# A change to a kernel

A Trainium2 kernel in Tile. Each change is traced through the code before it is run; then its result is given, and at the end why.

## The inputs

From the reference program:

~~~python
D_MODEL = 1024
BATCH = 1
SEQ = 128
DEPTH = 1
DEC_BATCH = 1
DEC_SEQ = 512
PAST_LEN = 128
GRID_W = 64
N_HEADS = 8
N_KV_HEADS = 2
HEAD_DIM = 128
KV_REP = N_HEADS // N_KV_HEADS
ATTN_W = N_HEADS * HEAD_DIM
KV_W = N_KV_HEADS * HEAD_DIM
ROPE_THETA = 10000.0
Q_BLOCK = 128
CONV_W = D_MODEL
CONV_K = 3
D_INNER = 2 * D_MODEL
SSD_HEADDIM = 64
N_SSD_HEADS = D_INNER // SSD_HEADDIM
N_SSD_GROUPS = 8
SSD_HPG = N_SSD_HEADS // N_SSD_GROUPS
D_STATE = 128
SSD_CONV_DIM = D_INNER + 2 * N_SSD_GROUPS * D_STATE
CHUNK = 128
D_FF = -(-8 * D_MODEL // 768) * 256
N_BRANCH = 3
IN_SIZES = (ATTN_W, KV_W, KV_W, CONV_W, CONV_W, CONV_W, D_INNER, SSD_CONV_DIM, 2 * N_SSD_HEADS, N_BRANCH * D_MODEL)
IN_DIM = sum(IN_SIZES)
EPS = 1e-6
kernel_name = 'hybrid_gated_attn_conv_ssd_diffusion_step'
_drawn_inputs = setup_inputs
def setup_inputs(seed: int = 0) -> dict:
    key = jax.random.key(seed)
    ks = iter(jax.random.split(key, 40))
    f32 = jnp.float32
    def nrm(shape, scale):
        return jax.random.normal(next(ks), shape, f32) * scale
    dt0 = jnp.exp(jax.random.uniform(next(ks), (DEPTH, 2, N_SSD_HEADS), f32, np.log(1e-3), np.log(1e-1)))
    return {
        'x_prompt': nrm((BATCH, SEQ, D_MODEL), 1.0),
        'x_sample': nrm((DEC_BATCH, DEC_SEQ, D_MODEL), 1.0),
        'c': nrm((DEC_BATCH, D_MODEL), 1.0),
        'cache_k': nrm((DEC_BATCH, DEPTH, PAST_LEN, N_KV_HEADS, HEAD_DIM), 1.0),
        'cache_v': nrm((DEC_BATCH, DEPTH, PAST_LEN, N_KV_HEADS, HEAD_DIM), 1.0),
        'state_ssd': nrm((DEC_BATCH, DEPTH, 2, N_SSD_HEADS, SSD_HEADDIM, D_STATE), 0.1),
        'c_ctx': nrm((D_MODEL,), 1.0),
        'ada_w': nrm((DEPTH, D_MODEL, 6 * D_MODEL), 0.5 * D_MODEL ** -0.5),
        'ada_b': nrm((DEPTH, 6 * D_MODEL), 0.02),
        'norm1_g': 1.0 + nrm((DEPTH, D_MODEL), 0.02),
        'norm2_g': 1.0 + nrm((DEPTH, D_MODEL), 0.02),
        'w_in': nrm((DEPTH, D_MODEL, IN_DIM), D_MODEL ** -0.5),
        'q_norm_g': 1.0 + nrm((DEPTH, HEAD_DIM), 0.02),
        'k_norm_g': 1.0 + nrm((DEPTH, HEAD_DIM), 0.02),
        'w_attn_o': nrm((DEPTH, ATTN_W, D_MODEL), ATTN_W ** -0.5),
        'conv_w': nrm((DEPTH, CONV_K, CONV_W), CONV_K ** -0.5),
        'w_conv_o': nrm((DEPTH, CONV_W, D_MODEL), CONV_W ** -0.5),
        'ssd_conv_w': nrm((DEPTH, CONV_K, SSD_CONV_DIM), CONV_K ** -0.5),
        'ssd_conv_b': nrm((DEPTH, SSD_CONV_DIM), 0.02),
        'ssd_dt_bias': dt0 + jnp.log(-jnp.expm1(-dt0)),
        'ssd_a_log': jnp.log(jax.random.uniform(next(ks), (DEPTH, 2, N_SSD_HEADS), f32, 1.0, 16.0)),
        'ssd_d': 1.0 + nrm((DEPTH, N_SSD_HEADS), 0.1),
        'ssd_norm_g': 1.0 + nrm((DEPTH, D_INNER), 0.02),
        'w_ssd_o': nrm((DEPTH, D_INNER, D_MODEL), D_INNER ** -0.5),
        'w_merge': nrm((DEPTH, D_MODEL, D_MODEL), D_MODEL ** -0.5),
        'ffn_w1': nrm((DEPTH, D_MODEL, 2 * D_FF), D_MODEL ** -0.5),
        'ffn_w2': nrm((DEPTH, D_FF, D_MODEL), D_FF ** -0.5),
    }
def setup_inputs(seed=0):
    import zlib
    import numpy as np
    out = dict(_drawn_inputs(seed))
    spreads = {}
    factors = {'cache_k': 8.0,
     'cache_v': 8.0,
     'state_ssd': 3.678,
     'norm2_g': 8.0,
     'q_norm_g': 8.0,
     'k_norm_g': 8.123,
     'ssd_d': 8.0,
     'ssd_norm_g': 21.422}
    for name, (base, spread) in spreads.items():
        noise = np.random.default_rng([zlib.crc32(name.encode()), seed]).standard_normal(out[name].shape)
        drawn = base * np.exp(spread * noise) if base else spread * noise
        out[name] = __import__('jax').numpy.asarray(drawn.astype(out[name].dtype))
    for name, factor in factors.items():
        out[name] = (out[name] * factor).astype(out[name].dtype)
    return out
~~~

## The kernel

This version passes the check below. Parts that the changes do not touch are left out, as marked.

~~~python
from contextlib import ExitStack, contextmanager
import numpy as np
import concourse.bass as bass
import concourse.tile as tile
from concourse import mybir
from concourse._compat import with_exitstack
F32 = mybir.dt.float32
F32R = mybir.dt.float32r
AF = mybir.ActivationFunctionType
ALU = mybir.AluOpType
AX = mybir.AxisListType
P = 128
D = 1024
KB = D // P
NLAT = 512
NCTX = 128
T = NLAT + NCTX
NT = T // P
HT = T // 2
NHEAD = 8
NKV = 2
HD = 128
NG = 8
HPG = 4
HP = 64
NS = 128
GW = HPG * HP
DFF = 2816
EPS = 1e-6
SCALE = HD ** -0.5
SEGS = ((0, NLAT), (NLAT, NCTX))
PIECES = ((0, 0, HT, 0), (1, HT, NLAT - HT, 0), (1, NLAT, NCTX, 1))
FF_PARTS = ((0, 1), (2, 3), (4, 5), (6, 7), (8, 9), (10,))
ADA_SPLIT = (1, 2)
C_ID, C_U, C_L, C_ONE, C_MF, C_MB = (i * P for i in range(6))
C_COS = 6 * P
C_SIN = C_COS + 4 * P
C_END = C_SIN + 4 * P
def f32(t):
    return t.bitcast(F32)
class Op:
    def __init__(self, hi, lo):
        self.hi, self.lo = hi, lo
    def __getitem__(self, i):
        return Op(self.hi[i], self.lo[i])
class Weights:
    def __init__(self, tiles):
        self.tiles = tiles
    def __getitem__(self, i):
        return self.tiles[i[1] // 4][i[0], i[1] % 4, i[2]]
class Quarters(Weights):
    def __getitem__(self, i):
        return self.tiles[i[1] // 4][i[0], i[2].start // P, i[1] % 4]
class PsumPool:
    def __init__(self, pool, n_acc):
        self.pool, self.n_acc = pool, n_acc
        self.tile = pool.tile
@with_exitstack
def layer_kernel(
    ctx: ExitStack,
    tc: tile.TileContext,
    consts, xF, cF, crows, cols, ada1, ada2, rows, w_dt, w_k, w_v, w_q, w_cv, w_x, w_bc, w_z,
    w_gt, w_ao, w_co, w_so, w_mg, w_f1, w_f2, cacheKT, cacheV, state,
    outF, new_k, new_v, new_s,
):
    nc = tc.nc
    pe, act, dve, pool = nc.tensor, nc.scalar, nc.vector, nc.gpsimd
    mult, add, sub = ALU.mult, ALU.add, ALU.subtract
    uid = [0]
    def nm(s):
        uid[0] += 1
        return f"{s}_{uid[0]}"
    const = ctx.enter_context(tc.tile_pool(name="const", bufs=1))
    hpool = ctx.enter_context(tc.tile_pool(name="hpool", bufs=2 * KB))
    wp = ctx.enter_context(tc.tile_pool(name="wp", bufs=2))
    fs = ctx.enter_context(tc.tile_pool(name="fs", bufs=8))
    dr = ctx.enter_context(tc.tile_pool(name="dr", bufs=1, space=bass.MemoryType.DRAM))
    def slot(p=None, tag="s", dt=F32, bufs=None):
        kw = {} if bufs is None else {"bufs": bufs}
        return (p or fs).tile([P, T], dt, tag=tag, name=nm(tag), **kw)
    cst = const.tile([P, C_COS], F32, name="cst")
    ident = cst[:, C_ID:C_ID + P]
    tri_f = cst[:, C_U:C_U + P]
    tri_b = cst[:, C_L:C_L + P]
    ones = cst[:, C_ONE:C_ONE + P]
    masks = cst[:, C_MF:C_MB + P].rearrange("p (d i) -> p d i", d=2)
    par = const.tile([P, cols.shape[1]], F32, name="par")
# ... lines 88 to 92 left out
    rws = const.tile([P, rows.shape[0]], F32, name="rws")
    gq, gk = rws[:, 0:128], rws[:, 128:256]
    dtb, alog, dskip = rws[:, 256:320], rws[:, 320:384], rws[:, 384:416]
    half = const.tile([P, 16], F32, name="half")
    dve.memset(half, -0.5)
    mod1 = const.tile([P, KB, 2, 2], F32, name="mod1")
    mod2 = const.tile([P, 32, 2], F32, name="mod2")
    A1 = const.tile([P, KB, 2], F32, name="A1")
    A2 = const.tile([P, KB, 2], F32, name="A2")
    ssq = const.tile([P, NT, NG], F32, name="ssq")
    D_o = dr.tile([NHEAD, P, T], F32, name="D_o")
    D_c = dr.tile([KB, P, T], F32, name="D_c")
    D_y = dr.tile([16, P, T], F32, name="D_y")
    D_a = dr.tile([64, T], F32, name="D_a")
    D_g = dr.tile([3 * KB, P, T], F32, name="D_g")
    psums = []
    def acc():
        return psums[-1].tile([P, 2, 512], F32, tag="acc", name=nm("acc"), bufs=psums[-1].n_acc)
    def mx():
        return psums[-1].tile([P, 512], F32, tag="mx", name=nm("mx"), bufs=8 - 2 * psums[-1].n_acc)
    @contextmanager
    def psum(n_acc):
        with tc.tile_pool(name=nm("psum"), bufs=2, space=bass.MemoryType.PSUM) as p:
            psums.append(PsumPool(p, n_acc))
            yield
            psums.pop()
    def split(hi_t, lo_t, src, scale=None):
        if scale is None:
            act.copy(hi_t, src)
            dve.tensor_tensor(lo_t, src, f32(hi_t), op=sub)
        else:
            act.mul(hi_t, src, scale)
            dve.scalar_tensor_tensor(lo_t, src, scale, f32(hi_t), op0=mult, op1=sub)
        return Op(hi_t, lo_t)
    def wtiles(shape):
        out = []
        for tag in ("wh", "wl"):
            t = wp.tile([P, 1024], F32R, tag=tag, name=nm(tag), bufs=4)
            n = int(np.prod(shape))
            names = " ".join("abc"[:len(shape)])
            out.append(t[:, :n].rearrange(f"p ({names}) -> p {names}", **dict(zip("abc", shape))))
        return Op(*out)
    def wraw(src, a, b, n=256):
        t = wp.tile([P, 4, 256], F32, tag="wr", name=nm("wr"), bufs=3)
        nc.sync.dma_start(t[:, :b - a, :n], src[:, a:b])
        return t[:, :b - a, :n]
    def wload(src, k=KB, n=256, urgent=True):
        out = []
        for a in range(0, k, 4):
            b = min(a + 4, k)
            raw, w = wraw(src, a, b, n), wtiles((b - a, n))
            with ExitStack() as pr:
                if urgent:
                    pr.enter_context(tc.high_priority())
                split(w.hi, w.lo, raw)
            out.append(w)
        return Weights(out)
    def qraw(src, a):
        t = wp.tile([P, 2, 4, P], F32, tag="wr", name=nm("wr"), bufs=3)
        nc.sync.dma_start(t, src[:, a])
        return t
    def qload(src):
        out = []
        for a in range(2):
            raw, w = qraw(src, a), wtiles((2, 4, P))
            with tc.high_priority():
                split(w.hi, w.lo, raw)
            out.append(w)
        return Quarters(out)
    def sload(src, sp):
        r0, r1 = qraw(src, 0), qraw(src, 1)
        s31, s24 = (sp.tile([P, 2, 4, P], F32, tag="ws", name=nm("ws"), bufs=2) for _ in range(2))
        w = [wtiles((2, 4, P)) for _ in range(4)]
        with tc.high_priority():
# ... lines 167 to 169 left out
            pool.tensor_tensor(s24[:, 1], s24[:, 0], r1[:, 0], op=add)
            split(w[0].hi[:, 0], w[0].lo[:, 0], r0[:, 0])
            split(w[0].hi[:, 1], w[0].lo[:, 1], s24[:, 0])
            split(w[1].hi, w[1].lo, s31)
            split(w[2].hi, w[2].lo, r1)
            split(w[3].hi[:, 0], w[3].lo[:, 0], s24[:, 1])
        return w
    def sunit(src, forms, uv, sp):
        w = sload(src, sp)
        a, b, c, d = (mx()[:, :HT] for _ in range(4))
        u, v = uv[:, 0], uv[:, 1]
        def product(out, q, form, more=False):
            for i in range(KB // 2):
                l, x = w[q // 2][:, q % 2, i], forms[form][i]
                for j, (y, z) in enumerate(((l.hi, x.hi), (l.hi, x.lo), (l.lo, x.hi))):
                    pe.matmul(out, y, z, start=not more and i == 0 and j == 0, stop=i == KB // 2 - 1 and j == 2,
                              skip_group_check=True)
        def quarters(g):
            product(a, 0, "B11")
            urgently(act.copy, u, a)
            product(b, 1, "T2")
            urgently(dve.tensor_tensor, u, u, b, op=sub)
# ... lines 192 to 194 left out
            urgently(dve.tensor_tensor, g[:, 3], v, d, op=sub)
            product(a, 4, "B21", True)
            product(c, 5, "T4", True)
            urgently(dve.tensor_tensor, g[:, 2], c, u, op=sub)
            product(d, 6, "B22", True)
            urgently(dve.tensor_tensor, g[:, 1], u, d, op=add)
            return a
        return quarters
    def half_op(p, tag, bufs=None):
        t = slot(p, tag, F32R, bufs)
        return Op(t[:, :HT], t[:, HT:])
    def sum_forms(forms, quarter, new, blocks=range(KB // 2), scratch=()):
        scratch = list(scratch)
        for n in ("T1", "T2", "T3", "T4"):
            forms.setdefault(n, [None] * 4)
        for i in blocks:
            b11, b12, b21, b22 = (quarter(n, i) for n in ("B11", "B12", "B21", "B22"))
            t12, t34 = v2(scratch.pop(0) if scratch else slot()), v2(slot())
            dve.tensor_tensor(t12[:, 0], b11, b12, op=sub)
            dve.tensor_tensor(t12[:, 1], t12[:, 0], b22, op=add)
            dve.tensor_tensor(t34[:, 0], b12, b22, op=sub)
            dve.tensor_tensor(t34[:, 1], b21, t12[:, 1], op=sub)
            for n, t in (("T1", t12[:, 0]), ("T2", t12[:, 1]), ("T3", t34[:, 0]), ("T4", t34[:, 1])):
                forms[n][i] = new()
                split(forms[n][i].hi, forms[n][i].lo, t)
    def mm3(out, l, r, start, stop):
        pe.matmul(out, l.hi, r.hi, start=start, stop=False)
        pe.matmul(out, l.hi, r.lo, start=False, stop=False)
        pe.matmul(out, l.lo, r.hi, start=False, stop=stop)
    def bank(ps, e):
        return ps[e][:, :HT] if isinstance(ps, tuple) else ps[:, e, :HT]
    def fblock(ps, w, m, b, k, halves=(0, 1), first=True, last=True, start=0):
        for i in range(start, k):
            l = w[:, i, m * P:(m + 1) * P]
            for j, (x, y) in enumerate(((l.hi, b[i].hi), (l.hi, b[i].lo), (l.lo, b[i].hi))):
                for e in halves:
                    pe.matmul(bank(ps, e), x, y[:, e * HT:(e + 1) * HT], start=first and i == 0 and j == 0,
                              stop=last and i == k - 1 and j == 2)
    def fparts(ps, w, m, n=4):
        s = KB // n
        for a in range(0, KB, s):
            fblock(ps, w, m, h, a + s, first=a == 0, last=a + s == KB, start=a)
            if a + s < KB:
                yield
    def flat(ps):
        return ps.rearrange("p a b -> p (a b)")[:, :T]
    def hv(ps):
        return ps[:, :, :HT]
    def v2(t):
        return t.rearrange("p (a b) -> p a b", a=2)
    def tblock(out, b, blk, w, n=256):
        for i in range(KB):
            mm3(out, b[i][:, blk * P:(blk + 1) * P], w[:, i, :n], i == 0, i == KB - 1)
    def rms_scale(dst, src, n, tmp_pool):
        t = tmp_pool.tile(list(src.shape), F32, tag="rms", name=nm("rms"))
        dve.tensor_scalar(t, src, 1.0 / n, EPS, op0=mult, op1=add)
        pool.tensor_tensor(dst, t, half[:src.shape[0], :src.shape[1]], op=ALU.pow)
    def rowcast(rs, parts, tmp):
        pr = acc()
        lo, hi = parts[0][0], parts[-1][0] + parts[-1][1]
        for a, n, c in parts:
            pe.matmul(flat(pr)[:, a - lo:a - lo + n], rs[:n, c:c + 1].to_broadcast([n, P]), ident[:n, :n], start=True, stop=True)
        rr = slot(tmp)
        dve.tensor_copy(rr[:, lo:hi], flat(pr)[:, :hi - lo])
        return rr
    def rstd(sq, parts, tp):
        st = acc()
        rs = tp.tile([P, len(parts)], F32, tag="rs", name=nm("rs"))
        sv = st[:, 0, :len(parts)]
        if any(n < P for _, n, _ in parts):
            dve.memset(sv, 0.0)
        for a, n, c in parts:
            pe.matmul(sv[:n, c:c + 1], sq[:, a:a + n], ones[:, 0:1], start=True, stop=True)
        rms_scale(rs, sv, D, tp)
        return rs
    def rstd_row(sq, parts, tp, tmp):
        return rowcast(rstd(sq, parts, tp), parts, tmp)
    TOKBLKS = [(t * P, P, t) for t in range(NT)]
    h = [Op(slot(hpool, "h", F32R), slot(hpool, "h", F32R)) for _ in range(KB)]
    GATES = [(br, mt) for br in range(3) for mt in range(4)]
    EARLY, PLAIN, SPARE = GATES[0], GATES[1:2], GATES[5:]
    normed = ExitStack()
    hf_pool = normed.enter_context(tc.tile_pool(name="normed", bufs=KB))
    hf = [slot(hf_pool, "hf") for _ in range(KB)]
    with tc.tile_pool(name="start", bufs=10) as sp, psum(2):
        cf = sp.tile([P, KB, 2], F32, name="cf", bufs=1)
        nc.sync.dma_start(cf, cF)
        aws = {}
        def modulation_load(k):
            aws[k] = sp.tile([P, KB, 256], F32, tag="aw", name=nm("aw"), bufs=4)
            nc.sync.dma_start(aws[k], ada1[k])
        xs = [slot(sp) for _ in range(KB)]
        for k in range(KB):
            nc.sync.dma_start(xs[k], xF[:, k, :])
            if k == 1:
                modulation_load(0)
        nc.sync.dma_start(cst, consts[:, :C_COS])
        nc.sync.dma_start(par, cols)
        modulation_load(1)
        modulation_load(2)
        th = sp.tile([P, KB, 2], F32, name="cth", bufs=1)
        act.activation(th, cf, AF.Tanh, scale=0.5)
        dve.scalar_tensor_tensor(cf, th, 1.0, cf, op0=add, op1=mult)
        dve.tensor_scalar(cf, cf, 0.5, None, op0=mult)
        cr4 = sp.tile([P, KB, 4], F32R, name="cr4", bufs=1)
        split(cr4[:, :, :2], cr4[:, :, 2:], cf)
        sq = slot(sp, "sq", bufs=3)
        act.activation(sq, xs[0], AF.Square)
        for k in range(1, KB):
            q = slot(sp, "sq", bufs=3)
            act.activation(q, xs[k], AF.Square)
            dve.tensor_tensor(sq, sq, q, op=add)
        comb = sp.tile([4, 2], F32, name="comb", bufs=1)
        dve.tensor_tensor(comb, ident[:4, :2], ident[:4, 2:4], op=add)
        rows1 = {}
        def modulation_split(k):
            aw = aws[k]
            ah = sp.tile([P, KB, 256], F32R, tag="ah", name=nm("ah"), bufs=1)
            al = sp.tile([P, KB, 256], F32R, tag="al", name=nm("al"), bufs=1)
            for i in range(0, KB, 4):
                split(ah[:, i:i + 4], al[:, i:i + 4], aw[:, i:i + 4])
            aws[k] = Op(ah, al)
        def modulation(k):
            pm, w = mx(), aws.pop(k)
            n = 4 if k in ADA_SPLIT else 2
            for i in range(KB):
                if k in ADA_SPLIT:
                    pe.matmul(pm[:n, :256], cr4[:, i, :], w.hi[:, i, :], start=i == 0, stop=False)
                    pe.matmul(pm[:n, :256], cr4[:, i, :], w.lo[:, i, :], start=False, stop=i == KB - 1)
                else:
                    pe.matmul(pm[:n, :256], cf[:, i, :], w[:, i, :], start=i == 0, stop=i == KB - 1)
            rows1[k] = sp.tile([P, 256], F32, tag="ms", name=nm("ms"), bufs=4)
            act.copy(rows1[k][:n, :], pm[:n, :256])
        def modulated(k):
            pt = mx()
            n = 4 if k in ADA_SPLIT else 2
            for e in range(2):
                pe.matmul(pt[:, 2 * e:2 * e + 2], rows1[k][:n, e * P:(e + 1) * P], comb[:n, :], start=True, stop=True)
            dve.tensor_tensor(mod1[:, k], pt[:, :4].rearrange("p (e s) -> p e s", s=2),
                              pv_["ab"][:, k:16:8].unsqueeze(2).to_broadcast([P, 2, 2]), op=add)
            dve.tensor_scalar(A1[:, k], mod1[:, k, 1], 1.0, pv_["n1"][:, k:k + 1], op0=add, op1=mult)
            dve.tensor_tensor(xs[k], xs[k], rr, op=mult)
            (a, n), (c, m) = SEGS
            act.activation(hf[k][:, a:a + n], xs[k][:, a:a + n], AF.Identity, scale=A1[:, k, 0:1], bias=mod1[:, k, 0, 0:1])
            dve.tensor_scalar(hf[k][:, c:c + m], xs[k][:, c:c + m], A1[:, k, 1:2], mod1[:, k, 0, 1:2], op0=mult, op1=add)
            split(h[k].hi, h[k].lo, hf[k])
        modulation(0)
        rs = rstd(sq, TOKBLKS, sp)
        for k in ADA_SPLIT:
            modulation_split(k)
            modulation(k)
        we = qload(w_gt[EARLY])
        for k in range(3, KB):
            modulation_load(k)
        rr = rowcast(rs, TOKBLKS, sp)
        modulation(3)
        early = [acc() for _ in range(2)]
        for k in range(KB):
            modulated(k)
            if k + 4 < KB:
                modulation(k + 4)
            for m in range(2):
                fblock(early[m], we, m, h, k + 1, first=k == 0, last=k == KB - 1, start=k)
        for m in range(2):
            g = slot()
            act.activation(v2(g), hv(early[m]), AF.Tanh, scale=0.5)
            nc.sync.dma_start(D_g[KB * EARLY[0] + 2 * EARLY[1] + m], g)
        nc.sync.dma_start(rws, rows.unsqueeze(0).to_broadcast([P, rows.shape[0]]))
    W64 = 64
    nlc = const.tile([P, NT, W64], F32, name="nlc")
    eas = const.tile([P, NT, W64], F32, name="eas")
    dte = const.tile([P, NT, W64], F32, name="dte")
    cd = const.tile([P, NT, W64], F32, name="cd")
    cw2 = const.tile([P, 128], F32, name="cw2")
    dve.tensor_scalar(cw2[:, :96], pv_["xcw"], 0.5, None, op0=mult)
    dve.tensor_scalar(cw2[:, 96:], pv_["xcb"], 0.5, None, op0=mult)
    def decays():
        N = NT * W64
        c3 = lambda x: x.rearrange("p (c n) -> p c n", n=W64)
        w = wload(w_dt, n=W64)
        ps = acc()
        for i in range(KB):
            l = w[:, i, :W64]
            for j, (x, y) in enumerate(((l.hi, h[i].hi), (l.hi, h[i].lo), (l.lo, h[i].hi))):
                for e in range(2):
                    pe.matmul(ps[:W64, e, :HT], x, y[:, e * HT:(e + 1) * HT], start=i == 0 and j == 0,
                              stop=i == KB - 1 and j == 2)
        dT = slot()
        act.copy(v2(dT)[:W64], hv(ps)[:W64])
        yield
        pd = mx()
        for t in range(NT):
            pe.transpose(pd[:, t * W64:(t + 1) * W64], dT[:W64, t * P:(t + 1) * P], ident[:W64, :W64])
        t4 = [slot() for _ in range(4)]
        v, u, s2, dt, q, acs, tot = [x[:, i * N:(i + 1) * N] for x in t4 for i in range(2)][:7]
        bc = lambda x: x.unsqueeze(1).to_broadcast([P, NT, W64])
        dve.tensor_tensor(c3(v), c3(pd[:, :N]), bc(dtb), op=add)
        dve.tensor_scalar(q, v, -1.0, None, op0=mult)
        dve.tensor_tensor(u, v, q, op=ALU.min)
        act.activation(u, u, AF.Exp)
        yield
        dve.tensor_scalar(q, u, 2.0, None, op0=add)
        dve.reciprocal(q, q)
        yield
        dve.tensor_tensor(u, u, q, op=mult)
        dve.tensor_tensor(s2, u, u, op=mult)
        n = 8
        dve.tensor_scalar(q, s2, 2.0 / (2 * n + 1), 2.0 / (2 * n - 1), op0=mult, op1=add)
        for j in range(n - 2, -1, -1):
            dve.tensor_tensor(q, q, s2, op=mult)
            dve.tensor_scalar(q, q, 2.0 / (2 * j + 1), None, op0=add)
            if j % 2 == 0:
                yield
        dve.tensor_tensor(q, q, u, op=mult)
        dve.scalar_tensor_tensor(dt, v, 0.0, q, op0=ALU.max, op1=add)
        av = const.tile([P, W64], F32, name="av")
# ... lines 411 to 413 left out
        yield
        pa = mx()
        dirs = lambda x, d: x.rearrange("p (c g d r) -> p c g d r", d=2, g=NG, c=NT)[:, :, :, d, :]
        for d, tri in ((0, tri_f), (1, tri_b)):
            for c in range(NT):
                pe.matmul(dirs(pa[:, :N], d)[:, c], tri, dirs(v, d)[:, c], start=True, stop=True)
        dve.tensor_copy(acs, pa[:, :N])
        pt = mx()
        pe.matmul(pt[:, :N], ones, v, start=True, stop=True)
        dve.tensor_copy(tot, pt[:, :N])
        yield
        flat2 = lambda x: x.rearrange("p c n -> p (c n)")
# ... lines 426 to 435 left out
        for t in range(NT):
            pe.transpose(flat(at)[:W64, t * P:(t + 1) * P], acs[:, t * W64:(t + 1) * W64], ident)
        asb = slot()
        act.copy(asb[:W64, :], flat(at)[:W64, :])
        nc.sync.dma_start(D_a, asb[:W64, :])
    def gate_proj(br, mt):
        w = qload(w_gt[br, mt])
        for m in range(2):
            g, ps = slot(), acc()
            yield from fparts(ps, w, m)
            act.activation(v2(g), hv(ps), AF.Tanh, scale=0.5)
            nc.sync.dma_start(D_g[KB * br + 2 * mt + m], g)
            yield
    def shifts(t, x, w0, w2):
        for a, n in SEGS:
            dve.scalar_tensor_tensor(t[:, a + 1:a + n], x[:, a:a + n - 1], w0, t[:, a + 1:a + n], op0=mult, op1=add)
            dve.scalar_tensor_tensor(t[:, a:a + n - 1], x[:, a + 1:a + n], w2, t[:, a:a + n - 1], op0=mult, op1=add)
    def urgently(f, *args, **kw):
        with tc.high_priority():
            return f(*args, **kw)
    def run(gen):
        for _ in gen:
            pass
    banks = ExitStack()
    banks.enter_context(psum(1))
    with tc.tile_pool(name="pj", bufs=2) as pj:
        def quads():
            return pj.tile([P, 4, HT], F32, tag="g4", name=nm("g4"), bufs=6)
        def rows_of(g):
            return g.rearrange("p q n -> p (q n)")
        forms = {"B11": [x[:, :HT] for x in h[:4]], "B12": [x[:, HT:] for x in h[:4]],
                 "B21": [x[:, :HT] for x in h[4:]], "B22": [x[:, HT:] for x in h[4:]]}
        def halves(n, i):
            e = int(n[2]) - 1
            return hf[i + 4 * (n[1] == "2")][:, e * HT:(e + 1) * HT]
        def gate_store(br, mt, g):
            for m in range(2):
                nc.sync.dma_start(D_g[KB * br + 2 * mt + m], rows_of(g)[:, m * T:(m + 1) * T])
        def plain_gate(br, mt):
            w, g = qload(w_gt[br, mt]), quads()
            for m in range(2):
                ps = mx(), mx()
                fblock(ps, w, m, h, KB)
                for e in range(2):
                    act.activation(g[:, 2 * m + e], bank(ps, e), AF.Tanh, scale=0.5)
            gate_store(br, mt, g)
        def sproj(src):
            g = quads()
            return sunit(src, forms, v2(slot(pj, "uv")), pj)(g), g
        def gate_unit(br, mt):
            a, g = sproj(w_gt[br, mt])
            act.activation(g[:, 0], a, AF.Tanh, scale=0.5)
            act.activation(g[:, 1:], g[:, 1:], AF.Tanh, scale=0.5)
            gate_store(br, mt, g)
        def conv_units(i):
            wc = pv_["cw"]
            a, u = sproj(w_cv[1, i])
            act.copy(u[:, 0], a)
            yield
            a, x = sproj(w_cv[2, i])
# ... lines 496 to 523 left out
    def spare_work():
        for x in SPARE[:-1]:
            yield from gate_proj(*x)
    spare = spare_work()
    with tc.tile_pool(name="att", bufs=2) as ap:
        cs = ap.tile([P, 8 * P], F32, name="cs", bufs=1)
# ... lines 530 to 532 left out
        NKT = T + P
        kT = [Op(ap.tile([P, NKT], F32R, name=nm("kh"), bufs=1), ap.tile([P, NKT], F32R, name=nm("kl"), bufs=1))
              for _ in range(NKV)]
        vv = Op(ap.tile([P, 6, 256], F32R, name="vh", bufs=1), ap.tile([P, 6, 256], F32R, name="vl", bufs=1))
        def heads_norm_rope(w, g, store=None, out=None):
            raw = ap.tile([P, NT, 256], F32, tag="raw", name=nm("raw"), bufs=3)
            out.append(raw)
            s = ap.tile([P, 2 * NT], F32, tag="ss", name=nm("ss"))
            r = ap.tile([P, 2 * NT], F32, tag="rr", name=nm("rr"))
            def scales(t):
                rms_scale(r[:, 2 * t:2 * t + 2], s[:, 2 * t:2 * t + 2], HD, ap)
            def norm(t):
                for j in range(2):
                    x = raw[:, t, j * P:(j + 1) * P]
                    dve.scalar_tensor_tensor(x, x, r[:, 2 * t + j:2 * t + j + 1], g, op0=mult, op1=mult)
                if store is not None and t == NT - 1:
                    nc.sync.dma_start(store, raw[:, NT - 1, :])
                if t < 4:
                    rope(t)
            def rope(t):
                x = raw[:, t, :].rearrange("p (h d) -> p h d", h=2)
                y = ap.tile([P, 2, P], F32, tag="tmp", name=nm("rot"), bufs=3)
                xv = x.rearrange("p h (i two) -> p h i two", two=2)
                yv = y.rearrange("p h (i two) -> p h i two", two=2)
                sv = sin(t).rearrange("p (i two) -> p i two", two=2)
                for e in range(2):
                    dve.tensor_tensor(yv[:, :, :, e], xv[:, :, :, 1 - e],
                                      sv[:, :, e].unsqueeze(1).to_broadcast([P, 2, 64]), op=mult)
                dve.tensor_tensor(x, x, cos(t).unsqueeze(1).to_broadcast([P, 2, P]), op=mult)
                dve.tensor_tensor(x, x, y, op=add)
            for t in range(NT):
                pq = mx()
                tblock(pq[:, :256], h, t, w)
                sq = ap.tile([P, 256], F32, tag="tmp", name=nm("sq"), bufs=3)
                act.copy(raw[:, t, :], pq[:, :256])
                for j in range(2):
                    act.activation(sq[:, j * P:(j + 1) * P], raw[:, t, j * P:(j + 1) * P], AF.Square,
# ... lines 570 to 575 left out
        def heads_T(raw, j, pieces):
            pt = acc()
            for t in range(NT):
                pe.transpose(flat(pt)[:, t * P:(t + 1) * P], raw[:, t, j * P:(j + 1) * P], ident)
            for dst, a, n in pieces:
                urgently(split, dst.hi, dst.lo, flat(pt)[:, a:a + n])
        gqs = ap.tile([P, P], F32, name="gqs", bufs=1)
        dve.tensor_scalar(gqs, gq, SCALE, None, op0=mult)
        kraw = []
        run(heads_norm_rope(wload(w_k), gk, new_k, kraw))
        wv = wload(w_v, urgent=False)
        for t in range(NT):
            pq = mx()
            tblock(pq[:, :256], h, t, wv)
            split(vv.hi[:, t, :], vv.lo[:, t, :], pq[:, :256])
            if t == NT - 1:
                vo = ap.tile([P, 256], F32, tag="tmp", name="vo", bufs=3)
                dve.tensor_copy(vo, pq[:, :256])
                nc.sync.dma_start(new_v, vo)
        cv = ap.tile([P, 256], F32, tag="tmp", name="cv", bufs=3)
        nc.sync.dma_start(cv, cacheV)
        split(vv.hi[:, 5, :], vv.lo[:, 5, :], cv)
        def scores(head, qT, qb):
            g = head // (NHEAD // NKV)
# ... lines 600 to 602 left out
            m = ap.tile([P, 4], F32, tag="m", name=nm("m"), bufs=4)
            if qb < 4:
                nk = T
                for l, r, first, last in ((q.hi, kT[g].hi, True, False), (q.hi, kT[g].lo, False, False),
                                          (q.lo, kT[g].hi, False, True)):
                    for e in range(2):
                        pe.matmul(ps[:, e, :HT], l, r[:, P + e * HT:P + (e + 1) * HT], start=first, stop=last)
                sc, po, ax = hv(ps), v2(pr), AX.XY
            else:
                nk = P
                mm3(ps[:, 0, :P], q, kT[g][:, :P], True, True)
                sc, po, ax = ps[:, 0, :P], pr[:, :P], AX.X
            urgently(dve.tensor_reduce, m[:, 0:1], sc, op=ALU.max, axis=ax, negate=True)
            urgently(act.activation, po, sc, AF.Exp, bias=m[:, 0:1], accum_out=m[:, 1:2])
            urgently(dve.reciprocal, m[:, 2:3], m[:, 1:2])
            urgently(dve.tensor_scalar, pr[:, :nk], pr[:, :nk], m[:, 2:3], None, op0=mult)
            return pr[:, :nk]
        def probs_T(pr):
            pt = acc()
            for i in range(pr.shape[1] // P):
                pe.transpose(flat(pt)[:, i * P:(i + 1) * P], pr[:, i * P:(i + 1) * P], ident)
            return flat(pt)[:, :pr.shape[1]]
        class Head:
            def __init__(self, head, qT):
                self.head, self.qT, self.g = head, qT, head // (NHEAD // NKV)
            def score(self, qb):
                self.pr = getattr(self, "pr", {})
                self.pr[qb] = scores(self.head, self.qT, qb)
            def turn(self, qb):
                pt = probs_T(self.pr.pop(qb))
                if qb == 4:
                    self.cT = Op(ap.tile([P, P], F32R, tag="cTh", name=nm("cTh"), bufs=1),
                                 ap.tile([P, P], F32R, tag="cTl", name=nm("cTl"), bufs=1))
                    urgently(split, self.cT.hi, self.cT.lo, pt)
                    return
                if qb % 2 == 0:
                    self.pT = getattr(self, "pT", {})
                    self.pT[qb // 2] = Op(ap.tile([P, NT, 256], F32R, tag="pTh", name=nm("pTh")),
                                 ap.tile([P, NT, 256], F32R, tag="pTl", name=nm("pTl")))
                i, pT = qb % 2, self.pT[qb // 2]
                urgently(split, pT.hi[:, :, i * P:(i + 1) * P], pT.lo[:, :, i * P:(i + 1) * P],
                      pt.rearrange("p (s q) -> p s q", q=P))
            def values(self, qb):
                v = vv[:, :, self.g * HD:(self.g + 1) * HD]
                if qb == 1:
                    self.ob = slot()
                if qb < 4:
                    if qb % 2:
                        pT, po = self.pT.pop(qb // 2), mx()
                        for s in range(NT):
                            mm3(po[:, :2 * P], v[:, s if s < 4 else 5, :], pT[:, s, :], s == 0, s == NT - 1)
                        act.copy(self.ob[:, (qb - 1) * P:(qb + 1) * P], po[:, :2 * P])
                else:
                    pc = mx()
                    mm3(pc[:, :P], v[:, 4, :], self.cT, True, True)
                    act.copy(self.ob[:, NLAT:], pc[:, :P])
                    nc.sync.dma_start(D_o[self.head], self.ob)
        def q_T(raw, j):
            qT = Op(slot(ap, "qh", F32R, 3), slot(ap, "ql", F32R, 3))
            heads_T(raw, j, ((qT, 0, T),))
            return qT
        def keys_T(j):
            heads_T(kraw[0], j, ((kT[j][:, P:P + NLAT], 0, NLAT), (kT[j][:, :P], NLAT, P)))
            ck = ap.tile([P, P], F32, tag="ck", name=nm("ck"), bufs=1)
            nc.sync.dma_start(ck, cacheKT[j])
            split(kT[j].hi[:, T:], kT[j].lo[:, T:], ck)
        raws = {i: [] for i in range(4)}
        def queries(i):
            return heads_norm_rope(wload(w_q[i]), gqs, None, raws[i])
# ... lines 672 to 680 left out
        def between():
            for i in (2, 3):
                for _ in queries(i):
                    yield
                    yield
            while True:
                yield
        fill = between()
# ... lines 689 to 708 left out
    with tc.tile_pool(name="ssd", bufs=2) as gp, psum(2):
        def group_proj(g, out):
            for wsrc, names in ((w_x[g], ("x0", "x1")), (w_bc[g], ("B", "C"))):
                w = wload(wsrc)
                for m, name in enumerate(names):
                    blk = 2 * g + m if name[0] == "x" else (16 + g if name == "B" else 24 + g)
                    ps = acc()
                    yield from fparts(ps, w, m, 2)
                    xr, t, th = slot(), slot(gp, name), slot()
                    act.copy(v2(xr), hv(ps))
                    act.activation(v2(t), hv(ps), AF.Identity, bias=cw2[:, 96 + blk:97 + blk],
                                   scale=cw2[:, 3 * blk + 1:3 * blk + 2])
# ... lines 721 to 726 left out
            zs = out["z"] = gp.tile([P, NT, GW], F32, tag="zs", name=nm("zs"))
            for t in range(NT):
                pz = mx()
                tblock(pz[:, :GW], h, t, w)
                th = gp.tile([P, GW], F32, tag="zt", name=nm("zt"))
# ... lines 732 to 734 left out
        def heads(t):
            return t.rearrange("p (r q) -> p r q", q=HP)
        class Group:
            def __init__(self, g, b):
                self.g, self.b = g, b
                self.xb = gp.tile([P, NT, 3 * P], F32, tag="xb", name=nm("xb"))
                self.pv = gp.tile([P, 4, 2, GW], F32, tag="pv", name=nm("pv"))
                nc.sync.dma_start(self.pv[:, 0, 0, :], state[g, :, 0, :])
                nc.sync.dma_start(self.pv[:, 3, 1, :], state[g, :, 1, :])
                self.xw = {}
            def turn(self, c):
                pt, xb, g8 = mx(), self.xb, 8 * self.g
                for i, n in enumerate(("x0", "x1", "B")):
                    pe.transpose(pt[:, i * P:(i + 1) * P], self.b[n][:, c * P:(c + 1) * P], ident)
                act.copy(xb[:, c, :], pt[:, :3 * P])
                d0, d1 = rng.get(c, (0, 2))
                nd = d1 - d0
                self.xw[c] = gp.tile([P, 2, GW], F32, tag="xw", name=nm("xw"), bufs=4)
# ... lines 753 to 758 left out
        def group_scan(this):
            g, b, xb, pv, xw, turn = this.g, this.b, this.xb, this.pv, this.xw, this.turn
            g8 = 8 * g
            ms, ys = {}, {}
            def state_of(c):
                d0, d1 = rng.get(c, (0, 2))
                ps = mx()
                pe.matmul(ps[:, d0 * GW:d1 * GW], xb[:, c, GW:], xw.pop(c)[:, d0:d1, :], start=True, stop=True)
                return ps
            def carry(d, c, ps):
                o = c + 1 if d == 0 else c - 1
                dve.tensor_tensor(heads(pv[:, o, d, :]), heads(pv[:, c, d, :]),
                                  cd[:, c, g8 + 4 * d:g8 + 4 * d + 4].unsqueeze(2).to_broadcast([P, HPG, HP]), op=mult)
                dve.tensor_tensor(pv[:, o, d, :], pv[:, o, d, :], ps[:, d * GW:(d + 1) * GW], op=add)
            def weights(c):
                tok = slice(c * P, (c + 1) * P)
                rw = gp.tile([P, 2, HPG, P], F32, tag="rw", name=nm("rw"))
# ... lines 776 to 780 left out
                ex = gp.tile([P, 2, HPG, P], F32, tag="ex", name=nm("ex"))
# ... lines 782 to 785 left out
                M = gp.tile([P, HPG * P], F32, tag="M", name=nm("M")).rearrange("p (r i) -> p r i", i=P)
                dve.tensor_tensor(M, ex[:, 0], ex[:, 1], op=add)
                pm = mx()
                pe.matmul(pm[:, :P], b["B"][:, tok], b["C"][:, tok], start=True, stop=True)
                dve.tensor_tensor(M, M, pm[:, :P].unsqueeze(1).to_broadcast([P, HPG, P]), op=mult)
                ms[c] = M
            def outputs(c):
                tok = slice(c * P, (c + 1) * P)
                M = ms.pop(c)
                py = mx()
                if c < 4:
                    pf = mx()
                    pe.matmul(pf, b["C"][:, tok], pv[:, c, :, :], start=True, stop=True)
                    t = gp.tile([P, 2 * GW], F32, tag="xw", name=nm("yo"), bufs=4)
                    dve.tensor_tensor(heads(t), heads(pf), eas[:, c, g8:g8 + 8].unsqueeze(2).to_broadcast([P, 8, HP]),
                                      op=mult)
                for r in range(HPG):
                    q = slice(r * HP, (r + 1) * HP)
                    pe.matmul(py[:, q], M[:, r, :], xb[:, c, q], start=True, stop=True)
                y = ys[c] = gp.tile([P, GW], F32, tag="y", name=nm("y"), bufs=3)
                dve.tensor_tensor(heads(y), heads(xb[:, c, :GW]),
# ... lines 807 to 812 left out
                jk = gp.tile([P, GW], F32, tag="zt", name=nm("jk"))
                act.activation(jk, y, AF.Square, accum_out=ssq[:, c, g:g + 1])
            def turn_back(c):
                y = ys.pop(c)
                pt = mx()
                for m in range(2):
                    pe.transpose(pt[:, m * P:(m + 1) * P], y[:, m * P:(m + 1) * P], ident)
                for m in range(2):
                    act.mul(yF[m][:, c * P:(c + 1) * P], pt[:, m * P:(m + 1) * P],
                            pv_["sg"][:, 2 * g + m:2 * g + m + 1])
            weights(4)
            yield
            ps = state_of(4)
            so = gp.tile([P, 2 * GW], F32, tag="M", name=nm("so"))
            act.copy(so, ps)
            nc.sync.dma_start(new_s[g], so)
            carry(0, 0, state_of(0))
# ... lines 830 to 864 left out
        def begin(g, b):
            this = Group(g, b)
            this.turn(4)
            this.turn(0)
            return this
        PARTS = (1, 1, 1, 2, 2, 2, 2, 1, 1)
# ... lines 871 to 873 left out
        for g in range(NG):
            nb, ahead = {}, None
            other = group_proj(g + 1, nb) if g + 1 < NG else spare
            for n, _ in enumerate(group_scan(this)):
                for _ in range(PARTS[n] if g + 1 < NG else 3):
                    next(other, None)
                if g + 1 == NG:
# ... lines 881 to 888 left out
    ph = ctx.enter_context(tc.tile_pool(name="ph", bufs=27))
    pt2 = ctx.enter_context(tc.tile_pool(name="pt2", bufs=2))
    modulation_pool = ExitStack()
    mo = modulation_pool.enter_context(tc.tile_pool(name="mo", bufs=2))
    banks = ExitStack()
    banks.enter_context(psum(4))
    def split_slots(raw, pl, scale=None, tag="s"):
        return split(slot(pl, tag, F32R), slot(pl, tag, F32R), raw, scale)
    def load_op(src, pl, tag="s", raw=None):
        if raw is None:
            raw = slot(ph, "raw", bufs=3)
            nc.sync.dma_start(raw, src)
        return split_slots(raw, pl, tag=tag)
    HD2 = D // 2
    mp = mo.tile([P, 2, 32, 2], F32, name="mp", bufs=1)
    def modulate():
        for q in range(2):
            cr = mo.tile([P, 2, HD2], F32, tag="cr", name=nm("cr"), bufs=1)
            nc.sync.dma_start(cr, crows[:, q * HD2:(q + 1) * HD2].unsqueeze(0).to_broadcast([P, 2, HD2]))
            for s in range(2):
                t = mo.tile([P, HD2], F32, tag="jk", name=nm("ct"), bufs=1)
                act.activation(t, cr[:, s, :], AF.Tanh, scale=0.5)
                dve.scalar_tensor_tensor(cr[:, s, :], t, 1.0, cr[:, s, :], op0=add, op1=mult)
            for m in range(32):
                aw = mo.tile([P, HD2], F32, tag="aw", name=nm("aw"), bufs=4)
                jk = mo.tile([P, HD2], F32, tag="jk", name=nm("jk"), bufs=1)
                nc.sync.dma_start(aw, ada2[m, :, q * HD2:(q + 1) * HD2])
                for s in range(2):
                    dve.tensor_tensor_reduce(jk, aw, cr[:, s, :], 0.5, 0.0, op0=mult,
                                             op1=add, accum_out=mp[:, q, m, s:s + 1])
                yield
# ... lines 920 to 924 left out
    def mod_step(n):
        for _ in range(n):
            next(mods, None)
    s8 = pt2.tile([P, NT], F32, name="s8")
    dve.tensor_reduce(s8, ssq, op=add, axis=AX.X)
    r8 = pt2.tile([P, NT], F32, name="r8")
# ... lines 931 to 933 left out
    def load_set(i):
        src, k0 = sets[i][:2]
        return [load_op(src[k0 + k], *((hpool, "h") if i % 2 else (ph, "s")), raw0.pop(0) if raw0 else None)
                for k in range(KB)]
    order = [(i, mt) for i in range(2) for mt in range(4)]
# ... lines 939 to 941 left out
    def gates_of(br, k):
        if (br, k) not in gates:
            gates[br, k] = slot()
            nc.sync.dma_start(gates[br, k], D_g[KB * br + k])
    def merge_op(k):
        mops[k] = split_slots(merged[k], ph, 0.5)
    mops = [None] * KB
    for n, (i, mt) in enumerate(order):
# ... lines 950 to 958 left out
        for m in range(2):
# ... lines 960 to 971 left out
            elif i == 1:
                dve.scalar_tensor_tensor(v2(gs), v2(gs), 1.0, hv(ps), op0=add, op1=mult)
            else:
                mg = slot(ph)
                dve.scalar_tensor_tensor(v2(mg), v2(gs), 1.0, hv(ps), op0=add, op1=mult)
# ... lines 977 to 986 left out
    ff = ctx.enter_context(tc.tile_pool(name="ff", bufs=2))
    def quads():
        return ff.tile([P, 4, HT], F32, tag="g4", name=nm("g4"), bufs=4)
# ... lines 990 to 994 left out
    BLKS = ([(0, P, 0), (P, P, 1), (2 * P, HT - 2 * P, 2)], [(HT, P, 0), (HT + P, P, 1), (HT + 2 * P, HT - 2 * P, 2)])
    def gated_add(dst, ps, gcol, k, halves):
        for e, a, n, s in PIECES:
            if e in halves:
                dve.scalar_tensor_tensor(dst[:, a:a + n], bank(ps, e)[:, a - e * HT:a - e * HT + n], gcol[:, k, s:s + 1],
                                         dst[:, a:a + n], op0=mult, op1=add)
    def merge_half(e):
        sl = slice(e * HT, (e + 1) * HT)
        sq = slot(ph)
        for mt in range(4):
            w = wload(w_mg[mt])
            for m in range(2):
# ... lines 1007 to 1009 left out
                gated_add(x1[k], ps, g1, k, (e,))
                q = slot() if k else sq
                act.activation(q[:, sl], x1[k][:, sl], AF.Square)
                if k:
                    dve.tensor_tensor(sq[:, sl], sq[:, sl], q[:, sl], op=add)
                yield sq if k == KB - 1 else None
    forms = {}
    hf = {}
    def norm_half(e, rs):
        rr = rowcast(rs, BLKS[e], fs)
        names = ("B11", "B21") if e == 0 else ("B12", "B22")
        for n in names:
            hf[n], forms[n] = quads(), [None] * 4
        for i in range(KB // 2):
            for n, k in zip(names, (i, i + 4)):
# ... lines 1025 to 1030 left out
                forms[n][i] = half_op(hpool, "h")
                split(forms[n][i].hi, forms[n][i].lo, y)
    def plain_half(ps, w, m, e):
        for i in range(KB):
            l, x = w[:, i, m * P:(m + 1) * P], forms[("B11", "B21", "B12", "B22")[2 * e + i // 4]][i % 4]
            for j, (y, z) in enumerate(((l.hi, x.hi), (l.hi, x.lo), (l.lo, x.hi))):
                pe.matmul(ps[:, e, :HT], y, z, start=i == 0 and j == 0, stop=i == KB - 1 and j == 2)
    aops = {}
    def hidden(i, raws):
        aops[i] = [split_slots(t, fs) for t in raws]
# ... lines 1041 to 1058 left out
    def sums(*blocks):
        sum_forms(forms, lambda n, i: hf[n][:, i], lambda: half_op(ph, "s"), blocks, tanhs)
    sums(0, 1)
    for n, (w, m) in enumerate(((wg, 0), (wg, 1), (wu, 0), (wu, 1))):
        plain_half(pss[n], w, m, 1)
        ps = hv(pss[n])
        if n < 2:
# ... lines 1066 to 1068 left out
            urgently(dve.scalar_tensor_tensor, ths[n], v2(tanhs[n]), 1.0, ps, op0=add, op1=mult)
        else:
            urgently(dve.scalar_tensor_tensor, ths[n - 2], ths[n - 2], 0.5, ps, op0=mult, op1=mult)
        if n == 1:
# ... lines 1073 to 1084 left out
    def ff_gate(i):
        g, th = quads(), quads()
        uv = v2(slot(ph))
        a = sunit(w_f1[0, i], forms, uv, ff)(g)
        act.activation(th[:, 0], a, AF.Tanh, scale=0.5)
        act.activation(th[:, 1:], g[:, 1:], AF.Tanh, scale=0.5)
        dve.scalar_tensor_tensor(th[:, 0], th[:, 0], 1.0, a, op0=add, op1=mult)
        dve.scalar_tensor_tensor(th[:, 1:], th[:, 1:], 1.0, g[:, 1:], op0=add, op1=mult)
        return th
    def ff_up(i, th):
        g = quads()
        uv = v2(slot(ph))
        a = sunit(w_f1[1, i], forms, uv, ff)(g)
        dve.scalar_tensor_tensor(th[:, 0], th[:, 0], 0.5, a, op0=mult, op1=mult)
        dve.scalar_tensor_tensor(th[:, 1:], th[:, 1:], 0.5, g[:, 1:], op0=mult, op1=mult)
        t = th.rearrange("p q n -> p (q n)")
        hidden(i, (t[:, :T], t[:, T:]))
    def ff_down(part):
        units = FF_PARTS[part]
        nb, ops = 2 * len(units), [o for i in units for o in aops.pop(i)]
        for mt in range(4):
            w = wload(w_f2[mt, :, 2 * units[0]:2 * units[0] + nb, :], k=nb)
            for m in range(2):
                k = 2 * mt + m
                ps = mx(), mx()
                fblock(ps, w, m, ops, nb)
                gated_add(x1[k], ps, g2, k, (0, 1))
                if part == len(FF_PARTS) - 1:
                    nc.sync.dma_start(outF[k], x1[k])
# ... lines 1114 to 1143 left out
def _wt(w, n=256):
    k, m = w.shape
    return np.ascontiguousarray(w.reshape(k // P, P, m // n, n).transpose(2, 1, 0, 3))
def _quarters(w):
    t = _wt(w)
    return t.reshape(*t.shape[:2], 2, 4, 2, P).transpose(0, 1, 2, 4, 3, 5)
def _colblk(v):
    return np.ascontiguousarray(v.reshape(-1, P).T)
_INS = ["consts", "xF", "cF", "crows", "cols", "ada1", "ada2", "rows", "w_dt", "w_k", "w_v", "w_q", "w_cv", "w_x",
        "w_bc", "w_z", "w_gt", "w_ao", "w_co", "w_so", "w_mg", "w_f1", "w_f2", "cacheKT", "cacheV", "state"]
_OUTS = [((KB, P, T), "float32"), ((P, 256), "float32"), ((P, 256), "float32"), ((NG, P, 2 * GW), "float32")]
# ... lines 1155 to 1200 left out
def kernel(**inputs):
    import concourse.bacc as bacc
    from concourse.bass_utils import run_bass_kernel_spmd
    nc = bacc.Bacc("TRN2", target_bir_lowering=False, num_devices=1, dynamic_dma_scratch_size=1024)
    arrays, args = {}, []
    for name, arr in _layout(inputs).items():
        arrays[f"in_{name}_dram"] = arr
        args.append(nc.dram_tensor(f"in_{name}_dram", arr.shape, mybir.dt.from_np(arr.dtype), kind="ExternalInput").ap())
    for i, (shape, dtype) in enumerate(_OUTS):
        args.append(nc.dram_tensor(f"out_{i}_dram", shape, mybir.dt.from_np(np.dtype(dtype)), kind="ExternalOutput").ap())
# ... lines 1211 to 1223 left out
~~~

## The check

Each version is built for the chip and then run in the instruction-level simulator with its race detector on. The run must end, and the outputs must be finite and agree with the reference within bounds. A version can fail by a data race, a semaphore race, a deadlock, NaN or inf, wrong values, a read of memory that it has not written, or a refusal by the build. The simulator fills memory that was never written with NaN and refuses most reads of bytes that still belong to an earlier tile. Tile gives a tile its slot at its first write; tiles of one tag take their slots in the order in which the code first writes them, while other ready work may be reordered; a deadlock over slots is found when the kernel is built.

## Change 1, to the kernel above

~~~diff
--- before.py
+++ after.py
@@ -31,7 +31,6 @@
 SEGS = ((0, NLAT), (NLAT, NCTX))
 PIECES = ((0, 0, HT, 0), (1, HT, NLAT - HT, 0), (1, NLAT, NCTX, 1))
 FF_PARTS = ((0, 1), (2, 3), (4, 5), (6, 7), (8, 9), (10,))
-ADA_SPLIT = (1, 2)
 C_ID, C_U, C_L, C_ONE, C_MF, C_MB = (i * P for i in range(6))
 C_COS = 6 * P
 C_SIN = C_COS + 4 * P
@@ -296,43 +295,21 @@
         act.activation(th, cf, AF.Tanh, scale=0.5)
         dve.scalar_tensor_tensor(cf, th, 1.0, cf, op0=add, op1=mult)
         dve.tensor_scalar(cf, cf, 0.5, None, op0=mult)
-        cr4 = sp.tile([P, KB, 4], F32R, name="cr4", bufs=1)
-        split(cr4[:, :, :2], cr4[:, :, 2:], cf)
         sq = slot(sp, "sq", bufs=3)
         act.activation(sq, xs[0], AF.Square)
         for k in range(1, KB):
             q = slot(sp, "sq", bufs=3)
             act.activation(q, xs[k], AF.Square)
             dve.tensor_tensor(sq, sq, q, op=add)
-        comb = sp.tile([4, 2], F32, name="comb", bufs=1)
-        dve.tensor_tensor(comb, ident[:4, :2], ident[:4, 2:4], op=add)
-        rows1 = {}
-        def modulation_split(k):
-            aw = aws[k]
-            ah = sp.tile([P, KB, 256], F32R, tag="ah", name=nm("ah"), bufs=1)
-            al = sp.tile([P, KB, 256], F32R, tag="al", name=nm("al"), bufs=1)
-            for i in range(0, KB, 4):
-                split(ah[:, i:i + 4], al[:, i:i + 4], aw[:, i:i + 4])
-            aws[k] = Op(ah, al)
         def modulation(k):
             pm, w = mx(), aws.pop(k)
-            n = 4 if k in ADA_SPLIT else 2
-            for i in range(KB):
-                if k in ADA_SPLIT:
-                    pe.matmul(pm[:n, :256], cr4[:, i, :], w.hi[:, i, :], start=i == 0, stop=False)
-                    pe.matmul(pm[:n, :256], cr4[:, i, :], w.lo[:, i, :], start=False, stop=i == KB - 1)
-                else:
-                    pe.matmul(pm[:n, :256], cf[:, i, :], w[:, i, :], start=i == 0, stop=i == KB - 1)
-            rows1[k] = sp.tile([P, 256], F32, tag="ms", name=nm("ms"), bufs=4)
-            act.copy(rows1[k][:n, :], pm[:n, :256])
-        def modulated(k):
-            pt = mx()
-            n = 4 if k in ADA_SPLIT else 2
             for e in range(2):
-                pe.matmul(pt[:, 2 * e:2 * e + 2], rows1[k][:n, e * P:(e + 1) * P], comb[:n, :], start=True, stop=True)
-            dve.tensor_tensor(mod1[:, k], pt[:, :4].rearrange("p (e s) -> p e s", s=2),
+                for i in range(KB):
+                    pe.matmul(pm[:, 2 * e:2 * e + 2], w[:, i, e * P:(e + 1) * P], cf[:, i, :], start=i == 0, stop=i == KB - 1)
+            dve.tensor_tensor(mod1[:, k], pm[:, :4].rearrange("p (e s) -> p e s", s=2),
                               pv_["ab"][:, k:16:8].unsqueeze(2).to_broadcast([P, 2, 2]), op=add)
             dve.tensor_scalar(A1[:, k], mod1[:, k, 1], 1.0, pv_["n1"][:, k:k + 1], op0=add, op1=mult)
+        def modulated(k):
             dve.tensor_tensor(xs[k], xs[k], rr, op=mult)
             (a, n), (c, m) = SEGS
             act.activation(hf[k][:, a:a + n], xs[k][:, a:a + n], AF.Identity, scale=A1[:, k, 0:1], bias=mod1[:, k, 0, 0:1])
@@ -340,21 +317,24 @@
             split(h[k].hi, h[k].lo, hf[k])
         modulation(0)
         rs = rstd(sq, TOKBLKS, sp)
-        for k in ADA_SPLIT:
-            modulation_split(k)
-            modulation(k)
         we = qload(w_gt[EARLY])
-        for k in range(3, KB):
+        modulation_load(3)
+        modulation(1)
+        for k in range(4, KB):
             modulation_load(k)
+        modulation(2)
         rr = rowcast(rs, TOKBLKS, sp)
-        modulation(3)
         early = [acc() for _ in range(2)]
-        for k in range(KB):
-            modulated(k)
-            if k + 4 < KB:
-                modulation(k + 4)
+        def stream(k):
             for m in range(2):
                 fblock(early[m], we, m, h, k + 1, first=k == 0, last=k == KB - 1, start=k)
+        for k in range(KB):
+            if k + 3 < KB:
+                modulation(k + 3)
+            modulated(k)
+            if k > 0:
+                stream(k - 1)
+        stream(KB - 1)
         for m in range(2):
             g = slot()
             act.activation(v2(g), hv(early[m]), AF.Tanh, scale=0.5)
~~~

### Trace

1. Hunks, in order.
   - `ADA_SPLIT` is removed.
   - `cr4`, `comb`, `rows1`, `modulation_split` and the tags "ah", "al", "ms" are removed from `sp`.
   - `modulation(k)` now uses weight blocks as the stationary operand and `cf[:, i, :]` as the moving one. It fills `pm[:, 0:4]` of one "mx" bank directly and writes `mod1[:, k]` and `A1[:, k]` itself.
   - `modulated(k)` loses its "mx" tile and its two DVE writes.
   - The load order changes: load 3, modulation 1, loads 4 to 7, modulation 2, then `rowcast`.
   - The main loop runs `modulation(k + 3)`, `modulated(k)`, `stream(k - 1)`, with a final `stream(KB - 1)`.

2. Does the new product have the right orientation? A matmul gives `lhsT.T @ rhs`.
   - Old: `cf[:, i, :]` (128x2) against `w[:, i, :]` (128x256) gave rows s by columns c. A second matmul with `comb` then turned `rows1[:n, e*P:(e+1)*P]` into 128x2. For n = 4, `comb` has ones at rows 0 and 2 for column 0 and at rows 1 and 3 for column 1, so it also added the hi and lo parts.
   - New: `w[:, i, e*P:(e+1)*P]` (128x128) and `cf[:, i, :]` (128x2) give 128x2 with element [c, s] equal to the sum over the contraction of w[c]·cf[s], summed over i = 0..7.
   - The result at `pm[:, 2 * e:2 * e + 2]` is the same quantity in the same (e s) order that `rearrange("p (e s) -> p e s", s=2)` reads. The layout agrees.

3. Are the operands legal? Both are F32 in SBUF, K = 128, M = 128, N = 2, and the output is fp32 in PSUM at byte 0 or 8 of a bank. `rstd` already issues F32 matmuls with N = 1. The DVE add takes one PSUM tensor and one SBUF broadcast, inside the one-PSUM-input limit that the Trainium skill gives for VectorE. Full F32 replaces a hi/lo pair for k = 1 and 2.

4. Do two groups in one bank destroy each other? For e = 0, i = 0 starts and i = 7 stops. Then e = 1, i = 0 starts. The skill's PSUM page says a `first_mm` clears the written bits of the whole bank over the quadrants written, not the data. It would harm a group that is still open, but e = 0 has had all eight matmuls by then. Matmuls start and complete in program order on TensorE.
   - Could the scheduler put an e = 1 start inside the e = 0 group? Both groups read the same `w` and `cf` and write one tile, so they become ready together and go out in code order. PE writes to one bank keep queue order.
   - Columns 0 and 1 have cleared bits when DVE reads, but their data remain. The removed `pt` was read after the same two-start sequence.

5. Who writes `cf` and `pv_` before the first `modulation(0)`? `cf` is finished by `dve.tensor_scalar(cf, cf, 0.5, None, op0=mult)`, above the call. `pv_` is a name set up in unprinted lines. Its "ab" and "n1" entries were read by the old `modulated(0)`, and `nc.sync.dma_start(par, cols)` stands before `modulation(0)` too. If these are views of `par`, the earlier read gets its wait from the access history.

6. Which "aw" slots are used (four of them)? Loads 0, 1, 2 take slots 0, 1, 2, and load 3 takes slot 3. Load 4 needs slot 0, freed by the matmuls of `modulation(0)`. Load 5 needs slot 1, freed by `modulation(1)`. Load 6 needs slot 2, freed by `modulation(2)`, which the code writes after load 6. Load 7 needs slot 3, freed by `modulation(3)` at loop trip 0.

7. Can loads 6 and 7 lock the SP queue? Loads 6 and 7 wait for `modulation(2)` and `modulation(3)`. These need aw2 and aw3, `cf`, a "mx" slot and whatever PE runs ahead of them.
   - aw2 and aw3 are issued before load 6, and `qload(w_gt[EARLY])` before load 3, so none of them sits behind a blocked load.
   - `rowcast` lies between the two modulations and needs `rs` and `ident`. `cst` was loaded earlier.
   - Nothing that `modulation(3)` requires is loaded after load 6. The old code already had load 7 ahead of the `modulation(3)` that frees its slot. No cycle forms.

8. "mx" has 8 - 2*2 = 4 slots. Each `pm` is read once by a DVE add in the same call, so its slot frees with no dependence on a later tile. At trip 0, `modulation(3)` takes the fourth. At trip 1, `modulation(4)` takes the slot of `modulation(0)`, long since drained.

9. "acc" has 2 slots: `st`, then `pr`, then `early[0]` and `early[1]`. `st` ends with `rms_scale`, and `pr` ends with the copy into `rr`. The early tiles are first written in `stream(0)`, at trip 1, when both are free.

10. Loop by hand.
    - k = 0: `modulation(3)`, `modulated(0)`, no stream.
    - k = 1: `modulation(4)`, `modulated(1)`, `stream(0)` with `first=True` and start at i = 0, j = 0.
    - k = 4: `modulation(7)`, `modulated(4)`, `stream(3)`.
    - k = 7: no modulation, `modulated(7)`, `stream(6)`. Afterwards `stream(7)` has last=True and stops at i = 7.
    - Each k streams once, and `h[k]` is split in `modulated(k)` before it. Modulations 0 to 7 occur once each, each after its load and before its `modulated`.
    - Inside `stream`, `k` is the parameter, so the outer loop variable is not captured.

11. Could the open `early` groups be cleared by interleaved matmuls? `modulation` writes "mx" banks, while `early` holds its own two banks per tile, with each half e in a separate bank. Live tiles never share a bank.

12. `mod1[:, k]` and `A1[:, k]` are now written up to three blocks ahead of the ACT reads, at distinct bytes. `xs[k]` and `rr` are still used only in `modulated`, after `rowcast`. The removed ACT copy of `rows1` carried waits only for `rows1`. Printed lines show no remaining user of `comb`, `cr4` or `ADA_SPLIT`. `_layout` is partly unprinted and nothing rests on it. Space only shrinks.

13. Weighing: no step leaves a fault. The riskiest new access is the second accumulation start in `pm`'s bank. It is closed by `stop=i == KB - 1` together with the e-outer loop, so the first group is complete before the clear. The waits of loads 6 and 7 end in modulations whose inputs are already issued. The forecast is that the version passes.

Verdict before the run: it passes the check (chance of passing: 92 in 100).

### Result

The version passed the check.

## Why change 1 passed

A near version read memory that it had not written, or went out of bounds:

~~~text
RuntimeError: Attempt to read data for sbuf tensor A1_76 (id: 12) accessed memory that's uninitialized
~~~

From that version to this one (the hunks that bear on the fault; 2 others are left out):

~~~diff
--- before.py
+++ after.py
@@ -305,31 +302,10 @@
             act.activation(q, xs[k], AF.Square)
             dve.tensor_tensor(sq, sq, q, op=add)
-        comb = sp.tile([4, 2], F32, name="comb", bufs=1)
-        dve.tensor_tensor(comb, ident[:4, :2], ident[:4, 2:4], op=add)
-        rows1 = {}
-        def modulation_split(k):
-            aw = aws[k]
-            ah = sp.tile([P, KB, 256], F32R, tag="ah", name=nm("ah"), bufs=1)
-            al = sp.tile([P, KB, 256], F32R, tag="al", name=nm("al"), bufs=1)
-            for i in range(0, KB, 4):
-                split(ah[:, i:i + 4], al[:, i:i + 4], aw[:, i:i + 4])
-            aws[k] = Op(ah, al)
         def modulation(k):
             pm, w = mx(), aws.pop(k)
-            n = 4 if k in ADA_SPLIT else 2
-            for i in range(KB):
-                if k in ADA_SPLIT:
-                    pe.matmul(pm[:n, :256], cr4[:, i, :], w.hi[:, i, :], start=i == 0, stop=False)
-                    pe.matmul(pm[:n, :256], cr4[:, i, :], w.lo[:, i, :], start=False, stop=i == KB - 1)
-                else:
-                    pe.matmul(pm[:n, :256], cf[:, i, :], w[:, i, :], start=i == 0, stop=i == KB - 1)
-            rows1[k] = sp.tile([P, 256], F32, tag="ms", name=nm("ms"), bufs=4)
-            act.copy(rows1[k][:n, :], pm[:n, :256])
-        def factors(k):
-            pt = mx()
-            n = 4 if k in ADA_SPLIT else 2
             for e in range(2):
-                pe.matmul(pt[:, 2 * e:2 * e + 2], rows1[k][:n, e * P:(e + 1) * P], comb[:n, :], start=True, stop=True)
-            dve.tensor_tensor(mod1[:, k], pt[:, :4].rearrange("p (e s) -> p e s", s=2),
+                for i in range(KB):
+                    pe.matmul(pm[:, 2 * e:2 * e + 2], w[:, i, e * P:(e + 1) * P], cf[:, i, :], start=i == 0, stop=i == KB - 1)
+            dve.tensor_tensor(mod1[:, k], pm[:, :4].rearrange("p (e s) -> p e s", s=2),
                               pv_["ab"][:, k:16:8].unsqueeze(2).to_broadcast([P, 2, 2]), op=add)
             dve.tensor_scalar(A1[:, k], mod1[:, k, 1], 1.0, pv_["n1"][:, k:k + 1], op0=add, op1=mult)
@@ -342,25 +318,22 @@
         modulation(0)
         rs = rstd(sq, TOKBLKS, sp)
-        for k in ADA_SPLIT:
-            modulation_split(k)
-            modulation(k)
-            factors(k - 1)
         we = qload(w_gt[EARLY])
-        for k in range(3, KB):
+        modulation_load(3)
+        modulation(1)
+        for k in range(4, KB):
             modulation_load(k)
+        modulation(2)
         rr = rowcast(rs, TOKBLKS, sp)
-        for k in range(3, 6):
-            modulation(k)
-            factors(k - 1)
         early = [acc() for _ in range(2)]
-        for k in range(KB):
-            modulated(k)
-        for k in range(KB):
+        def stream(k):
             for m in range(2):
                 fblock(early[m], we, m, h, k + 1, first=k == 0, last=k == KB - 1, start=k)
-            if k + 6 < KB:
-                modulation(k + 6)
-            if k + 5 < KB:
-                factors(k + 5)
+        for k in range(KB):
+            if k + 3 < KB:
+                modulation(k + 3)
+            modulated(k)
+            if k > 0:
+                stream(k - 1)
+        stream(KB - 1)
         for m in range(2):
             g = slot()
~~~

The place that could most easily have broken is the order of writes to `mod1[:, k]` and `A1[:, k]` against the reads in `modulated(k)`. Tile takes its dependencies from the order in which the code is traced, so a read traced before the first write of its bytes has nothing to wait for.

In the near version `factors` wrote those bytes. Calls for 0 to 4 stood before the loop. Then `modulated(k)` ran for all eight k, and only the later loop called `factors(k + 5)`, that is, for 5, 6 and 7. `modulated(5)` therefore read `A1[:, 5, 0:1]` before anything had written it. The message names `A1` as uninitialized; k = 5 as the first block is likely, since the message gives no index.

In this version the two DVE writes of `factors` stand inside `modulation`. Modulations 0, 1 and 2 precede the loop, and `modulation(k + 3)` precedes `modulated(k)` in each trip, so block 5 is written at trip 2 and read at trip 5, and block 7 is written at trip 4 and read at trip 7. The second `start` in `pm` is also sound: the loop over e is outermost, so the first group has stopped before the bits are cleared, and the PSUM page says that bits are cleared, not data.

On a chip. No chip run of this version is shown, and a pass in the simulator leaves that open.

The trace in hindsight. The forecast was right. Step 10 decided it: modulations 0 to 7 occur once each, "each after its load and before its `modulated`". That is the order the near version broke, although step 13 ranked the second accumulation start as the riskiest access.

Step 12 is false in "carried waits only for `rows1`": `act.copy(rows1[k][:n, :], pm[:n, :256])` read `pm`, so it also waited for the matmuls and held that "mx" slot. The DVE add into `mod1[:, k]` now does both. Step 12 is also false in saying that `xs[k]` is used only in `modulated`: the `AF.Square` activations read every `xs[k]` before `modulation(0)`, and the in-place multiply by `rr` is traced after those reads.

Step 5 rested on left-out lines for `pv_`, and step 4's issue order inside the scheduler was partly assumed. The result settles both for the simulator, along with the slot waits of loads 6 and 7.

To carry over. When a producer helper is merged, split or moved to another loop, list the index at which each trip writes and reads, and check that every index is written in traced order before its first read, the last few indices included.
